# A change to a kernel

A Trainium2 kernel in Tile. Each change is traced through the code before it is run; then its result is given, and at the end why.

## The inputs

From the reference program:

~~~python
D_MODEL = 1024
BATCH = 1
SEQ = 512
DEPTH = 1
N_META = 16
ATT_HEADS = 4
ATT_HEAD_DIM = 64
ATT_V_DIM = 2 * ATT_HEAD_DIM
REC_HEADS = 4
REC_DK = 128
REC_DV = 128
ATT_WIDTH = ATT_HEADS * ATT_V_DIM
REC_WIDTH = REC_HEADS * REC_DV
MIX_WIDTH = ATT_WIDTH + REC_WIDTH
COL_SIZES = (
    ATT_HEADS * 2 * ATT_HEAD_DIM,
    ATT_HEADS * 2 * ATT_HEAD_DIM,
    ATT_WIDTH,
    REC_HEADS * REC_DK,
    REC_HEADS * REC_DK,
    REC_WIDTH,
    REC_WIDTH,
)
IN_COLS = sum(COL_SIZES)
SPLIT_POINTS = tuple(int(v) for v in np.cumsum(COL_SIZES)[:-1])
Q_BLOCK = 128
REC_CHUNK = 64
ROPE_THETA = 10000.0
PEER_HEADS = 8
PEER_QUERY_DIM = 256
N_KEYS = 128
N_EXPERTS = N_KEYS * N_KEYS
PEER_TOPK = 16
PEER_BLOCK = 128
EPS = 1e-6
kernel_name = "hymba_diffattn_hgrn2_peer"
_drawn_inputs = setup_inputs
def setup_inputs(seed: int = 0) -> dict:
    key = jax.random.key(seed)
    ks = jax.random.split(key, 18)
    nrm = jax.random.normal
    f32 = jnp.float32
    return {
        "x": nrm(ks[0], (BATCH, SEQ, D_MODEL), f32),
        "meta_tokens": nrm(ks[1], (N_META, D_MODEL), f32),
        "mix_norm_w": 1.0 + 0.02 * nrm(ks[2], (DEPTH, D_MODEL), f32),
        "w_in": nrm(ks[3], (DEPTH, D_MODEL, IN_COLS), f32) * D_MODEL ** -0.5,
        "rec_lb_logits": 0.5 * nrm(ks[4], (DEPTH + 1, REC_HEADS * REC_DK), f32),
        "rec_norm_w": 1.0 + 0.02 * nrm(ks[5], (DEPTH, REC_HEADS, REC_DV), f32),
        "diff_lambda_q1": 0.1 * nrm(ks[6], (DEPTH, ATT_HEAD_DIM), f32),
        "diff_lambda_k1": 0.1 * nrm(ks[7], (DEPTH, ATT_HEAD_DIM), f32),
        "diff_lambda_q2": 0.1 * nrm(ks[8], (DEPTH, ATT_HEAD_DIM), f32),
        "diff_lambda_k2": 0.1 * nrm(ks[9], (DEPTH, ATT_HEAD_DIM), f32),
        "diff_subln_w": 1.0 + 0.02 * nrm(ks[10], (DEPTH, ATT_V_DIM), f32),
        "w_out": nrm(ks[11], (DEPTH, MIX_WIDTH, D_MODEL), f32) * MIX_WIDTH ** -0.5,
        "ffn_norm_w": 1.0 + 0.02 * nrm(ks[12], (DEPTH, D_MODEL), f32),
        "peer_w_query": nrm(ks[13], (DEPTH, D_MODEL, PEER_HEADS * PEER_QUERY_DIM), f32) * D_MODEL ** -0.5,
        "peer_subkeys": nrm(ks[14], (DEPTH, PEER_HEADS, 2, N_KEYS, PEER_QUERY_DIM // 2), f32) * (PEER_QUERY_DIM // 2) ** -0.5,
        "peer_u": nrm(ks[15], (DEPTH, N_EXPERTS, D_MODEL), f32) * D_MODEL ** -0.5,
        "peer_v": nrm(ks[16], (DEPTH, N_EXPERTS, D_MODEL), f32) * PEER_HEADS ** -0.5,
        "final_norm_w": 1.0 + 0.02 * nrm(ks[17], (D_MODEL,), f32),
    }
def setup_inputs(seed=0):
    import zlib
    import numpy as np
    out = dict(_drawn_inputs(seed))
    spreads = {}
    factors = {'rec_norm_w': 39.647,
     'diff_lambda_q1': 2.709,
     'diff_lambda_k2': 6.442,
     'diff_subln_w': 26.11,
     'final_norm_w': 23.655,
     'ffn_norm_w': 17.73}
    for name, (base, spread) in spreads.items():
        noise = np.random.default_rng([zlib.crc32(name.encode()), seed]).standard_normal(out[name].shape)
        drawn = base * np.exp(spread * noise) if base else spread * noise
        out[name] = __import__('jax').numpy.asarray(drawn.astype(out[name].dtype))
    for name, factor in factors.items():
        out[name] = (out[name] * factor).astype(out[name].dtype)
    return out
~~~

## The kernel

This version passes the check below. Parts that the changes do not touch are left out, as marked.

~~~python
from contextlib import ExitStack
import concourse.bass as bass
import concourse.tile as tile
from concourse import mybir
from concourse.masks import make_identity
from concourse._compat import with_exitstack
F32 = mybir.dt.float32
F32R = mybir.dt.float32r
F16 = mybir.dt.float16
U32 = mybir.dt.uint32
U8 = mybir.dt.uint8
I16 = mybir.dt.int16
AF = mybir.ActivationFunctionType
OP = mybir.AluOpType
AX = mybir.AxisListType
PSUM = bass.MemoryType.PSUM
DRAM = bass.MemoryType.DRAM
P = 128
D = 1024
KC = D // P
NMETA = 16
SEQ = 512
T = NMETA + SEQ
HALF = T // 2
NTB = SEQ // P
NH = 4
NSET = 16
PH = 8
TOPK = 16
NK = 128
EPS = 1e-6
LAM_INIT = 0.2
FMIN = -3.4028234663852886e38
LEVELS = [1, 2, 4, 8, 16, 32, 64]
ND = 3
DTOK = ND * P
SP = 3
GS = 2.0 ** 14
GB = 32
GI = 4
CBLK = [(0, 1, 16), (1, 1, 8), (2, 2, 5), (4, 4, 3), (8, 8, 1)]
NCAND = sum(n * m for _, n, m in CBLK)
RING = 40
HP = 4
RATE = 0.9
DRAIN = 0.3
W2 = 10
LAG = 2
def row_bcast(ap, n, parts=P):
    return bass.AP(tensor=ap.tensor, offset=ap.offset, ap=[[0, parts], [1, n]])
# ... lines 51 to 76 left out
):
    nc = tc.nc
    V, S, G, PE = nc.vector, nc.scalar, nc.gpsimd, nc.tensor
    def dump(name, ap):
        if dbg is not None and name in dbg:
            nc.sync.dma_start(dbg[name], ap)
    persist = ctx.enter_context(tc.tile_pool(name="persist", bufs=1))
    dram = ctx.enter_context(tc.tile_pool(name="dram", bufs=1, space=DRAM))
    h_dram = dram.tile([SEQ, D], F32, name="h_dram")
    g_dram = dram.tile([DTOK // GB, NK, NK, GB], F32, name="g_dram")
    ident = persist.tile([P, P], F32, name="ident")
    make_identity(nc, ident)
    nhalf = persist.tile([P, 32], F32, name="nhalf")
    V.memset(nhalf, -0.5)
    def rstd(dst, ssq, n, width):
        G.tensor_scalar(dst, ssq, 1.0 / n, EPS, op0=OP.mult, op1=OP.add)
        G.tensor_tensor(dst, dst, nhalf[: dst.shape[0], :width], op=OP.pow)
    def split(hi, lo, src, eng=None):
        S.activation(hi, src, AF.Copy)
        (eng or V).tensor_tensor(lo, src, hi.bitcast(F32), op=OP.subtract)
    def mm3(ps, ah, al, bh, bl, first, last):
        PE.matmul(ps, ah, bh, start=first, stop=False)
        PE.matmul(ps, ah, bl, start=False, stop=False)
        PE.matmul(ps, al, bh, start=False, stop=last)
    with ExitStack() as fr:
        rstack = fr.enter_context(ExitStack())
        pa = fr.enter_context(tc.tile_pool(name="pa", bufs=8, space=PSUM))
        pp = pm = pl = psc = pa
        mixp = fr.enter_context(tc.tile_pool(name="mixp", bufs=1, side="right"))
        mixed = mixp.tile([P, NTB, D], F32, name="mixed")
        ssq = mixp.tile([P, NTB, 8], F32, name="ssq")
        rgw = mixp.tile([P, NTB, 512], F32, name="rgw")
        sub8 = mixp.tile([P, P], F32, name="sub8")
        with ExitStack() as pr:
            fc = pr.enter_context(tc.tile_pool(name="fc", bufs=1))
            xp = rstack.enter_context(tc.tile_pool(name="xp", bufs=1, side="right", reuse_waits="tile"))
            wp = rstack.enter_context(tc.tile_pool(name="wp", bufs=2, side="right", reuse_waits="tile"))
            hp_ = pr.enter_context(tc.tile_pool(name="hp", bufs=1))
            tp = pr.enter_context(tc.tile_pool(name="tp", bufs=2))
            hstack = pr.enter_context(ExitStack())
            hg = hstack.enter_context(tc.tile_pool(name="hg", bufs=1, reuse_waits="tile"))
            def w_piece(i):
                wh = wp.tile([P, KC, 256], F32R, name="wh")
                wl = wp.tile([P, KC, 256], F32R, name="wl")
                for s in range(2):
                    ks = slice(s * 4, s * 4 + 4)
                    wr = wp.tile([P, 4, 256], F32, name="wr", bufs=3)
                    nc.sync.dma_start(wr, w_in[i, :, ks])
                    split(wh[:, ks], wl[:, ks], wr)
                return wh, wl
            mw = fc.tile([P, KC], F32, name="mw")
            nc.sync.dma_start(mw, mixw)
            xh = xp.tile([P, KC, T], F32R, name="xh")
            xl = xp.tile([P, KC, T], F32R, name="xl")
            XR = []
            def x_part(kc):
                xr = tp.tile([P, T], F32, name="xr", tag="w2", bufs=W2)
                nc.sync.dma_start(xr, xT[:, kc, :])
                S.activation(xh[:, kc, :], xr, AF.Copy, scale=mw[:, kc : kc + 1])
                V.scalar_tensor_tensor(
                    xl[:, kc, :], xr, mw[:, kc : kc + 1], xh[:, kc, :].bitcast(F32), op0=OP.mult, op1=OP.subtract
                )
                XR.append(xr)
            halves = [(0, HALF), (HALF, T)]
            w_first = [wp.tile([P, KC, 256], F32R, name=n) for n in ("wh", "wl")]
            first = [pp.tile([P, HALF], F32, name="ps_t", tag="pa") for _ in range(4)]
            for kc in range(KC):
                if kc % 2 == 0:
                    wr = wp.tile([P, 4, 256], F32, name="wr", bufs=3)
# ... lines 146 to 155 left out
            def proj_t(w, cb, lo, hi):
                wh, wl = w
                ps = pp.tile([P, hi - lo], F32, name="ps_t", tag="pa")
                for kc in range(KC):
                    cs = slice(cb * P, cb * P + P)
                    mm3(ps, wh[:, kc, cs], wl[:, kc, cs], xh[:, kc, lo:hi], xl[:, kc, lo:hi], kc == 0, kc == KC - 1)
                return ps
            def proj_n(w, lo, hi):
                wh, wl = w
                ps = pp.tile([P, 256], F32, name="ps_n", tag="pa")
                for kc in range(KC):
                    mm3(
                        ps[: hi - lo], xh[:, kc, lo:hi], xl[:, kc, lo:hi], wh[:, kc], wl[:, kc], kc == 0, kc == KC - 1
                    )
                return ps
            def natural(piece0, name, pool):
                dst = pool.tile([P, NTB, 512], F32, name=name)
                dm = pool.tile([NMETA, 512], F32, name=name + "m")
                ws = {}
                steps = []
                def step(i, tb):
                    if i not in ws:
                        ws[i] = w_piece(piece0 + i)
                    cs = slice(i * 256, i * 256 + 256)
                    if tb < NTB:
                        ps = proj_n(ws[i], NMETA + tb * P, NMETA + tb * P + P)
                        S.activation(dst[:, tb, cs], ps, AF.Copy, scale=rv[:, tb : tb + 1])
                    else:
                        ps = proj_n(ws[i], 0, NMETA)
                        S.activation(dm[:, cs], ps[:NMETA], AF.Copy, scale=rv[:NMETA, NTB : NTB + 1])
# ... lines 186 to 188 left out
                return dst, dm, steps
            def run_one(steps):
                if steps:
                    f, *a = steps.pop(0)
                    f(*a)
            Q, QF, KR, FF = [], [], [], []
# ... lines 195 to 202 left out
            ones = fc.tile([P, 1], F32, name="ones")
            V.memset(ones, 1.0)
            pss = pm.tile([P, NTB + 1], F32, name="pss", tag="pa")
# ... lines 206 to 209 left out
            rv = fc.tile([P, NTB + 1], F32, name="rv")
# ... lines 211 to 214 left out
            rb = xp.tile([P, T], F32, name="rb")
            prb = pm.tile([P, 4, P], F32, name="prb", tag="pa")
# ... lines 217 to 219 left out
            prm = pm.tile([P, NMETA], F32, name="prm", tag="pa")
            PE.transpose(prm, rv[:NMETA, NTB : NTB + 1].to_broadcast([NMETA, P]), ident[:NMETA, :NMETA])
            V.tensor_copy(rb[:, :NMETA], prm)
            lg = fc.tile([P, 2, NH], F32, name="lg")
            nc.sync.dma_start(lg, lbl)
            lmx = fc.tile([P, NH], F32, name="lmx")
# ... lines 226 to 231 left out
            lb = fc.tile([P, NH], F32, name="lb")
            V.tensor_tensor(lb, lg[:, 0], lmx, op=OP.mult)
            oml = fc.tile([P, NH], F32, name="oml")
            V.tensor_scalar(oml, lb, -1.0, 1.0, op0=OP.mult, op1=OP.add)
            for pc in range(2):
                for cb in range(2):
                    h = pc * 2 + cb
                    z = tp.tile([P, T], F32, name="zf", tag="w2", bufs=W2)
# ... lines 240 to 246 left out
                    f = hp_.tile([P, T], F32, name=f"f{h}", tag=f"f{h}")
                    S.activation(f, z, AF.Sigmoid)
                    V.tensor_scalar(f, f, oml[:, h : h + 1], lb[:, h : h + 1], op0=OP.mult, op1=OP.add)
                    k = hg.tile([P, T], F32, name=f"k{h}")
# ... lines 251 to 253 left out
            lq = fc.tile([P, 4, 64], F32, name="lq")
            nc.sync.dma_start(lq.rearrange("p a b -> p (a b)"), row_bcast(lqk, 256))
            lsum = fc.tile([P, 2], F32, name="lsum")
            lpr = fc.tile([P, 2, 64], F32, name="lpr")
# ... lines 258 to 260 left out
            lam = fc.tile([P, 1], F32, name="lam")
# ... lines 262 to 265 left out
            recb = fc.tile([P, 512], F32, name="recb")
            nc.sync.dma_start(recb, row_bcast(recw, 512))
            msk = fc.tile([P, 8, P], U8, name="msk")
            for l in range(0, 8, 4):
                mf = tp.tile([P, 4, P], F32, name="mf", tag="w2", bufs=W2)
                nc.sync.dma_start(mf, masks[:, l : l + 4, :])
                G.tensor_copy(msk[:, l : l + 4, :], mf)
            cm = fc.tile([P, P], mybir.dt.bfloat16, name="cm")
            nc.gpsimd.dma_start(cm, cmask)
            idb = fc.tile([P, P], mybir.dt.bfloat16, name="idb")
            V.tensor_copy(idb, ident)
            cosr = xp.tile([P, T], F32, name="cosr")
            sinr = xp.tile([P, T], F32, name="sinr")
# ... lines 279 to 282 left out
            for pc in range(2):
                w = w_piece(2 + pc)
                for cb in range(2):
                    h = pc * 2 + cb
                    ps = proj_t(w, cb, NMETA, T)
                    z = tp.tile([P, T], F32, name="zq", tag="w2", bufs=W2)
                    V.tensor_tensor(z[:, :SEQ], ps, rb[:, NMETA:], op=OP.mult)
                    q = hg.tile([P, SEQ], F32, name=f"q{h}")
                    S.activation(q, z[:, :SEQ], AF.Sigmoid)
                    V.tensor_tensor(q, q, z[:, :SEQ], op=OP.mult)
                    qf = hg.tile([P, SEQ], F32, name=f"qf{h}")
                    V.tensor_tensor(qf, q, FF[h][:, NMETA:], op=OP.mult)
                    Q.append(q)
                    QF.append(qf)
            AT = [hg.tile([P, NTB, P], F32, name=f"at{h}") for h in range(NH)]
            TOT = [(FF[h], NMETA) for h in range(NH)]
            def product(h, l, rhs):
                ps = pl.tile([P, NTB, P], F32, name="ps_l", tag="pa")
                for c in range(NTB):
                    cs = slice(NMETA + c * P, NMETA + c * P + P)
                    PE.matmul(ps[:, c, :], KR[h][:, cs], rhs[:, c * P : c * P + P], start=True, stop=True)
                m = msk[:, l : l + 1, :].to_broadcast([P, NTB, P])
                V.copy_predicated(AT[h], m, ps)
            def level(h, li, L):
                qf, k = QF[h], KR[h]
                tot, off = TOT[h]
                product(h, li + 1, qf)
                nb = SEQ // L
                tr = tot[:, off : off + nb].rearrange("p (b two) -> p b two", two=2)
                qv = qf.rearrange("p (b two l) -> p b two l", two=2, l=L)[:, :, 1, :]
                V.tensor_tensor(qv, qv, tr[:, :, 0:1].to_broadcast([P, nb // 2, L]), op=OP.mult)
                if L < NMETA:
                    ta = tot[:, : off + nb].rearrange("p (b two) -> p b two", two=2)
                    kv = k.rearrange("p (b two l) -> p b two l", two=2, l=L)[:, :, 0, :]
                else:
                    ta = tr
                    kv = k[:, NMETA:].rearrange("p (b two l) -> p b two l", two=2, l=L)[:, :, 0, :]
                n2 = ta.shape[1]
                V.tensor_tensor(kv, kv, ta[:, :, 1:2].to_broadcast([P, n2, L]), op=OP.mult)
                nt = hg.tile([P, n2], F32, name=f"tot{L}", tag=f"tot{L}", bufs=NH)
                V.tensor_tensor(nt, ta[:, :, 0], ta[:, :, 1], op=OP.mult)
                TOT[h] = nt, (NMETA // (2 * L) if L < NMETA else 0)
            vr, vrm, vsteps = natural(4, "vr", hg)
            for h in range(NH):
                G.memset(AT[h], 0.0)
                product(h, 0, Q[h])
            run_one(vsteps)
            for li, L in enumerate(LEVELS):
                for h in range(NH):
                    level(h, li, L)
                    if (li * NH + h) % 3 == 2:
                        run_one(vsteps)
            while vsteps:
                run_one(vsteps)
            va, vam, vsteps = natural(12, "va", hp_)
            def keys(h):
                k = KR[h]
                pk = pm.tile([P, 4, P], F32, name="pk", tag="pa")
                PE.transpose(pk[:NMETA, 0, :], k[:, :NMETA], ident)
                for c in range(NTB - 1):
                    PE.transpose(pk[:, c + 1, :], k[:, NMETA + c * P : NMETA + c * P + P], ident)
                kn = tp.tile([P, 4, P], F32, name="kn", tag="w2", bufs=W2)
                V.tensor_copy(kn[:NMETA, 0], pk[:NMETA, 0])
                S.activation(kn[:, 1:], pk[:, 1:], AF.Copy)
                return kn
            def states(h, kn):
                tot = TOT[h][0]
                pu = pm.tile([P, 4, P], F32, name="pu", tag="pa")
                hs = slice(h * P, h * P + P)
                PE.matmul(pu[:, 0, :], kn[:NMETA, 0, :], vrm[:, hs], start=True, stop=True)
                for c in range(NTB - 1):
                    PE.matmul(pu[:, c + 1, :], kn[:, c + 1, :], vr[:, c, hs], start=True, stop=True)
                st = tp.tile([P, 4, P], F32, name="st", tag="w2", bufs=W2)
                V.tensor_copy(st[:, 0], pu[:, 0])
                for c in range(NTB - 1):
                    V.scalar_tensor_tensor(
                        st[:, c + 1], st[:, c], tot[:, c : c + 1], pu[:, c + 1], op0=OP.mult, op1=OP.add
                    )
                return st
            def outputs(h, st):
                qf = QF[h]
                hs = slice(h * P, h * P + P)
                po = pm.tile([P, NTB, P], F32, name="po", tag="pa")
                for c in range(NTB):
                    PE.matmul(po[:, c, :], AT[h][:, c, :], vr[:, c, hs], start=True, stop=False)
                    PE.matmul(po[:, c, :], qf[:, c * P : c * P + P], st[:, c, :], start=False, stop=True)
                S.activation(mixed[:, :, 512 + h * P : 512 + h * P + P], po, AF.Copy)
                for c in range(NTB):
                    junk2 = tp.tile([P, P], F32, name="junk2", tag="junk2")
                    S.activation(junk2, po[:, c, :], AF.Square, accum_out=ssq[:, c, 4 + h : 5 + h])
            KN, ST = {}, {}
            for n in range(NH + 2):
                if n < NH:
                    KN[n] = keys(n)
                run_one(vsteps)
                if 0 <= n - 1 < NH:
                    ST[n - 1] = states(n - 1, KN.pop(n - 1))
                if n - 2 >= 0:
                    outputs(n - 2, ST.pop(n - 2))
                    run_one(vsteps)
            while vsteps:
                run_one(vsteps)
            hstack.close()
            aqp = pr.enter_context(tc.tile_pool(name="aqp", bufs=1, reuse_waits="tile"))
            AQ, AK = [], []
            for which, lst, lo in ((8, AQ, NMETA), (10, AK, 0)):
                for pc in range(2):
                    w = w_piece(which + pc)
                    for cb in range(2):
                        n = T - lo
                        raw = tp.tile([P, T], F32, name="raw", tag="w2", bufs=W2)
                        segs = [(lo, T)] if n <= 512 else [(0, HALF), (HALF, T)]
                        for a, b in segs:
                            ps = proj_t(w, cb, a, b)
                            S.activation(raw[:, a - lo : b - lo], ps, AF.Copy, scale=0.125 if lo else 1.0)
                        rot = tp.tile([P, T], F32, name="rot", tag="w2", bufs=W2)
                        for g in range(4):
                            src = (g ^ 1) * 32
                            nc.sync.dma_start(rot[g * 32 : g * 32 + 32, :n], raw[src : src + 32, :n])
                        hh = pc * 2 + cb
                        V.tensor_tensor(rot[:, :n], rot[:, :n], sinr[:, lo:], op=OP.mult)
                        if lo:
                            r = aqp.tile([P, 2, SEQ], F32, name=f"aq{hh}")
                            G.memset(r[64:, 0], 0.0)
                            G.memset(r[:64, 1], 0.0)
                            V.tensor_tensor(raw[:, :n], raw[:, :n], cosr[:, lo:], op=OP.mult)
                            for p2 in range(2):
                                r0 = slice(p2 * 64, p2 * 64 + 64)
                                V.tensor_tensor(r[r0, p2], raw[r0, :n], rot[r0, :n], op=OP.add)
                        else:
                            r = hp_.tile([P, T], F32, name=f"ak{hh}", tag=f"f{hh}")
                            V.tensor_tensor(r, raw, cosr, op=OP.mult)
                            V.tensor_tensor(r, r, rot, op=OP.add)
                        lst.append(r)
            def scores(h, tb):
                nk = NMETA + (tb + 1) * P
                segs = [(0, nk)] if nk <= 512 else [(0, HALF), (HALF, T)]
                ls = tp.tile([P, 2], F32, name="ls", tag="ls", bufs=4)
                pr_ = []
                pss = []
                for p2 in range(2):
                    for a, b in segs:
                        ps = psc.tile([P, b - a], F32, name="ps_s", tag="pa")
                        lastseg = b == nk
                        PE.matmul(ps, AQ[h][:, p2, tb * P : tb * P + P], AK[h][:, a:b], start=True, stop=not lastseg)
                        if lastseg:
                            PE.matmul(ps[:, b - a - P :], idb, cm, start=False, stop=True)
                        pss.append(ps)
                ns = len(segs)
                nm = tp.tile([P, 4], F32, name="nm", tag="nm", bufs=4)
                for i, ps in enumerate(pss):
                    V.tensor_reduce(nm[:, i : i + 1], ps, axis=AX.X, op=OP.max, negate=True)
                if ns > 1:
                    V.tensor_tensor(nm[:, 0::2], nm[:, 0::2], nm[:, 1::2], op=OP.min)
                for p2 in range(2):
                    pe = tp.tile([P, T], F32, name="pe", tag="w2", bufs=W2)
                    l2 = tp.tile([P, 2], F32, name="l2", tag="l2", bufs=4) if ns > 1 else None
                    for i, (a, b) in enumerate(segs):
                        S.activation(
                            pe[:, a:b],
                            pss[p2 * ns + i],
                            AF.Exp,
                            bias=nm[:, p2 * ns : p2 * ns + 1],
                            accum_out=(l2[:, i : i + 1] if ns > 1 else ls[:, p2 : p2 + 1]),
                        )
                    if ns > 1:
                        V.tensor_tensor(ls[:, p2 : p2 + 1], l2[:, 0:1], l2[:, 1:2], op=OP.add)
                    pr_.append(pe)
                V.reciprocal(ls, ls)
                V.tensor_tensor(ls[:, 1:2], ls[:, 1:2], lam, op=OP.mult)
                p0, p1 = pr_
                V.tensor_scalar(p1[:, :nk], p1[:, :nk], ls[:, 1:2], None, op0=OP.mult)
                V.scalar_tensor_tensor(p0[:, :nk], p0[:, :nk], ls[:, 0:1], p1[:, :nk], op0=OP.mult, op1=OP.subtract)
                return h, tb, p0
            def turn(h, tb, p0):
                wt = tp.tile([P, NTB, P], F32, name="wt", tag="w2", bufs=W2)
                ptr = pm.tile([P, NTB, P], F32, name="ptr", tag="pa")
                for c in range(tb + 1):
                    PE.transpose(ptr[:, c, :], p0[:, NMETA + c * P : NMETA + c * P + P], ident)
                S.activation(wt[:, : tb + 1], ptr[:, : tb + 1], AF.Copy)
                wtm = tp.tile([NMETA, P], F32, name="wtm", tag="wtm")
                ptm = pl.tile([NMETA, P], F32, name="ptm", tag="pa")
                PE.transpose(ptm, p0[:, :NMETA], ident)
                S.activation(wtm, ptm, AF.Copy)
                return h, tb, wt, wtm
            def mix(h, tb, wt, wtm):
                hs = slice(h * P, h * P + P)
                po = pm.tile([P, P], F32, name="poa", tag="pa")
                PE.matmul(po, wtm, vam[:, hs], start=True, stop=False)
                for c in range(tb + 1):
                    PE.matmul(po, wt[:, c, :], va[:, c, hs], start=False, stop=(c == tb))
                S.activation(mixed[:, tb, hs], po, AF.Copy)
                junk2 = tp.tile([P, P], F32, name="junk2", tag="junk2")
                S.activation(junk2, po, AF.Square, accum_out=ssq[:, tb, h : h + 1])
            wg = {}
            def rg_step(i, tb):
                if i not in wg:
                    wg[i] = w_piece(6 + i)
                cs = slice(i * 256, i * 256 + 256)
                ps = proj_n(wg[i], NMETA + tb * P, NMETA + tb * P + P)
                S.activation(rgw[:, tb, cs], ps, AF.Copy, scale=rv[:, tb : tb + 1])
            def rg_done():
                for tb in range(NTB):
                    sg = tp.tile([P, 512], F32, name="sg", tag="w2", bufs=W2)
                    S.activation(sg, rgw[:, tb], AF.Sigmoid)
                    V.tensor_tensor(sg, sg, recb, op=OP.mult)
                    V.tensor_tensor(rgw[:, tb], sg, rgw[:, tb], op=OP.mult)
            rsteps = [(rg_step, i, tb) for i in range(2) for tb in range(NTB)]
            order = [(h, tb) for tb in range(NTB) for h in range(NH)]
            for _ in range(1):
                run_one(rsteps)
            A, B, F = [], [], []
            M, X, xbn_box = {}, {}, []
            def s1(tb):
                rs = tq.tile([P, 8], F32, name="rs", tag="rs", bufs=NTB)
                rstd(rs, ssq[:, tb], P, 8)
                for h in range(NH):
                    hs = slice(h * P, h * P + P)
                    V.scalar_tensor_tensor(
                        mixed[:, tb, hs], mixed[:, tb, hs], rs[:, h : h + 1], sub8, op0=OP.mult, op1=OP.mult
                    )
                    h2 = slice(512 + h * P, 512 + h * P + P)
                    V.scalar_tensor_tensor(
                        mixed[:, tb, h2], mixed[:, tb, h2], rs[:, 4 + h : 5 + h], rgw[:, tb, hs], op0=OP.mult, op1=OP.mult
                    )
                mh = tq.tile([P, KC, P], F32R, name="mh", tag="mh")
                ml = tq.tile([P, KC, P], F32R, name="ml", tag="ml")
                for g in range(2):
                    pt = pm.tile([P, 4, P], F32, name="pt", tag="pa")
                    for i in range(4):
                        PE.transpose(pt[:, i, :], mixed[:, tb, (g * 4 + i) * P : (g * 4 + i + 1) * P], ident)
                    split(mh[:, g * 4 : g * 4 + 4], ml[:, g * 4 : g * 4 + 4], pt)
                M[tb] = mh, ml
            def s2(tb, s):
                mh, ml = M[tb]
                if s == 0:
                    X[tb] = tq.tile([P, D], F32, name="xn2", tag="xn2")
                    nc.sync.dma_start(X[tb], x[tb * P : tb * P + P, :])
                xn = X[tb]
                cs = slice(s * 512, s * 512 + 512)
                ps = pp.tile([P, 512], F32, name="ps_o", tag="pa")
                for kc in range(KC):
                    mm3(ps, mh[:, kc], ml[:, kc], woh[:, kc, cs], wol[:, kc, cs], kc == 0, kc == KC - 1)
                V.tensor_tensor(xn[:, cs], ps, xn[:, cs], op=OP.add)
                if s == 0:
                    return
                nc.sync.dma_start(h_dram[tb * P : tb * P + P, :], xn)
                hss = tq.tile([P, 2], F32, name="hss", tag="hss")
                xb = xbn_box[0] if tb == SP else tq.tile([P, D], F32, name="xb", tag="xb", bufs=ND)
                S.activation(xb, xn, AF.Square, accum_out=hss[:, 0:1])
                rstd(hss[:, 1:2], hss[:, 0:1], D, 1)
                V.scalar_tensor_tensor(xb, xn, hss[:, 1:2], ffb, op0=OP.mult, op1=OP.mult)
                X[tb] = xb
            def wo_part(kc):
                wr = tq.tile([P, D], F32, name="wor", tag="xb", bufs=ND)
                nc.sync.dma_start(wr, w_out[kc * P : kc * P + P, :])
                split(woh[:, kc], wol[:, kc], wr, G if kc % 2 == 0 else None)
            side = []
            for n, (h, tb) in enumerate(order):
                A.append(scores(h, tb))
                for _ in range([0, 1, 2, 3, 4, 5, 6].count(n)):
                    run_one(rsteps)
                if len(A) > LAG:
                    B.append(turn(*A.pop(0)))
                run_one(F)
                if len(B) > 1:
                    mix(*B.pop(0))
                if n == 6:
                    rg_done()
                    rstack.close()
                    wo = fr.enter_context(tc.tile_pool(name="wo", bufs=1, side="right", reuse_waits="tile"))
                    tq = fr.enter_context(tc.tile_pool(name="tq", bufs=2, side="right", reuse_waits="tile"))
                    ffb = wo.tile([P, D], F32, name="ffb")
                    nc.sync.dma_start(ffb, row_bcast(ffnw, D))
                    woh = wo.tile([P, KC, D], F32R, name="woh")
                    wol = wo.tile([P, KC, D], F32R, name="wol")
                    side += [(wo_part, kc) for kc in range(KC)]
                run_one(side)
                run_one(side)
                if n == 9:
                    F += [(s1, 0), (s2, 0, 0), (s2, 0, 1)]
                if n == 11:
                    F += [(s1, 1), (s2, 1, 0), (s2, 1, 1)]
                if n == 14:
                    F += [(s1, 2), (s2, 2, 0), (s2, 2, 1)]
            while A or B:
                if A:
                    B.append(turn(*A.pop(0)))
                mix(*B.pop(0))
                if len(F) > 2:
                    run_one(F)
            while len(F) > 1:
                run_one(F)
            s1(SP)
            run_one(F)
        xbp = ctx.enter_context(tc.tile_pool(name="xbp", bufs=1, reuse_waits="tile"))
        xbn_ = xbp.tile([P, D], F32, name="xbn")
        xbn_box.append(xbn_)
        xbh = xbp.tile([P, KC, SEQ], F32R, name="xbh")
        xbl = xbp.tile([P, KC, SEQ], F32R, name="xbl")
        pst = ctx.enter_context(tc.tile_pool(name="pst", bufs=2, reuse_waits="tile"))
        def u_piece(src, eng=None):
            r = pst.tile([P, KC, P], F32, name="ur", bufs=3)
            nc.sync.dma_start(r, src)
            h = pst.tile([P, KC, P], F32R, name="uh", bufs=3)
            l = pst.tile([P, KC, P], F32R, name="ul", bufs=3)
            split(h, l, r, eng)
            return h, l
        def s3(tb, xb, pool, tag):
            for g in range(2):
                pt = pool.tile([P, 4, P], F32, name="pt", tag=tag)
                for i in range(4):
                    PE.transpose(pt[:, i, :], xb[:, (g * 4 + i) * P : (g * 4 + i + 1) * P], ident)
                ts = slice(tb * P, tb * P + P)
                split(xbh[:, g * 4 : g * 4 + 4, ts], xbl[:, g * 4 : g * 4 + 4, ts], pt)
        qw_first = u_piece(wq[0], G)
        s2(SP, 0)
        s3(0, X.pop(0), pm, "pa")
        s3(1, X.pop(1), pm, "pa")
        s2(SP, 1)
        s3(2, X.pop(2), pm, "pa")
    ringp = ctx.enter_context(tc.tile_pool(name="ringp", bufs=RING, reuse_waits="tile"))
    ph = ctx.enter_context(tc.tile_pool(name="ph", bufs=2, space=PSUM))
    spp = ctx.enter_context(tc.tile_pool(name="spp", bufs=1))
    pieces = {}
    def h_load(i, eng=None):
        if i < NK and i not in pieces:
            pieces[i] = u_piece(uT[i], eng)
    def h_parts(i, eng=None, n=1):
        h_load(i, eng)
        if eng is not None and i + 1 < RING:
            h_load(i + 1, eng)
        uh, ul = pieces.pop(i)
        ps = ph.tile([P, DTOK], F32, name="ps_h", tag="ph")
        for kc in range(KC):
            mm3(ps, uh[:, kc], ul[:, kc], xbh[:, kc, :DTOK], xbl[:, kc, :DTOK], kc == 0, kc == KC - 1)
            if kc == KC - 1:
                hr = ringp.tile([P, DTOK], F32, name="hr", tag="hr")
                S.activation(hr, ps, AF.Gelu)
                ring.append(hr)
            if (kc + 1) % (KC // n) == 0:
                yield
    exp_idx = spp.tile([P, P], U32, name="exp_idx")
    exp_g = spp.tile([P, P], F32, name="exp_g")
    ring = []
    with ExitStack() as rt:
        rc = rt.enter_context(tc.tile_pool(name="rc", bufs=1))
        qs = rt.enter_context(ExitStack())
        rw = qs.enter_context(tc.tile_pool(name="rq", bufs=2))
        pq = rt.enter_context(tc.tile_pool(name="pq", bufs=2, space=PSUM))
        pg = rt.enter_context(tc.tile_pool(name="pg", bufs=4, space=PSUM))
        skt = rw.tile([P, NSET, NK], F32, name="skt", bufs=1)
        nc.sync.dma_start(skt, sk)
        io16 = rc.tile([P, 16], F16, name="io16")
        io128 = rc.tile([P, P, 4], F16, name="io128")
        io_f = rc.tile([P, P], F32, name="io_f")
        G.iota(io_f, pattern=[[1, P]], base=0, channel_multiplier=0, allow_small_or_imprecise_dtypes=True)
        V.tensor_copy(io16, io_f[:, :16])
        starts = rc.tile([P, 16], I16, name="starts")
        o = 0
        for a0, na, nb in CBLK:
            for a in range(a0, a0 + na):
                G.memset(starts[:, a : a + 1], float(o))
                o += nb
        V.tensor_copy(io128, io_f.unsqueeze(2).to_broadcast([P, P, 4]))
        SVA = rc.tile([P, NTB, NSET, TOPK], F32, name="sva")
        SV = [SVA[:, tb] for tb in range(NTB)]
        SI = [rc.tile([P, NSET, TOPK], U32, name=f"si{tb}") for tb in range(NTB)]
        TSA = rc.tile([P, NTB, PH, TOPK], F32, name="tsa")
        TS = [TSA[:, tb] for tb in range(NTB)]
        TI = [rc.tile([P, PH, TOPK], U32, name=f"ti{tb}") for tb in range(NTB)]
        def top16(vals, n, vdst, idst):
            t = rw.tile([P, n], F32, name="t16", tag=f"t16_{n}")
            V.max(vdst[:, 0:8], vals)
            V.max_index(idst[:, 0:8], vdst[:, 0:8], vals)
            V.match_replace(out=t, in_to_replace=vdst[:, 0:8], in_values=vals, imm_value=FMIN)
            V.max(vdst[:, 8:16], t)
            V.max_index(idst[:, 8:16], vdst[:, 8:16], t)
        for s in range(NSET):
            wh, wl = u_piece(wq[s], G) if s else qw_first
            ps = pq.tile([P, SEQ], F32, name="ps_q", tag="pq")
            parts = [slice(0, 256), slice(256, SEQ)] if s == 0 else [slice(0, SEQ)]
            for part in parts:
                if part.start:
                    s3(SP, X.pop(SP), pg, "pg")
                for kc in range(KC):
                    mm3(ps[:, part], wh[:, kc], wl[:, kc], xbh[:, kc, part], xbl[:, kc, part], kc == 0, kc == KC - 1)
            qT = rw.tile([P, SEQ], F32, name="qT")
            S.activation(qT, ps, AF.Copy)
            pss = pg.tile([P, NTB, NK], F32, name="pss", tag="pg")
            for tb in range(NTB):
                PE.matmul(pss[:, tb, :], qT[:, tb * P : tb * P + P], skt[:, s, :], start=True, stop=True)
            for tb in range(NTB):
                top16(pss[:, tb, :], NK, SV[tb][:, s, :], SI[tb][:, s, :])
            if s % 2 == 1:
                hh = s // 2
                cand = rw.tile([P, NTB, NCAND], F32, name="cand")
                o = 0
                for a0, na, nb in CBLK:
                    G.tensor_tensor(
                        cand[:, :, o : o + na * nb].rearrange("p t (a b) -> p t a b", b=nb),
                        SVA[:, :, s - 1, a0 : a0 + na].unsqueeze(3).to_broadcast([P, NTB, na, nb]),
                        SVA[:, :, s, :nb].unsqueeze(2).to_broadcast([P, NTB, na, nb]),
                        op=OP.add,
                    )
                    o += na * nb
                for tb in range(NTB):
                    top16(cand[:, tb], NCAND, TS[tb][:, hh, :], TI[tb][:, hh, :])
        qs.close()
        rw = rt.enter_context(tc.tile_pool(name="rg", bufs=2, reuse_waits="tile"))
        steps = (None for i in range(RING) for _ in h_parts(i, G, HP))
        def run_ahead(n):
            for _ in range(n):
                next(steps, None)
        def route(tb):
            idx = []
            def pick(which, sel, op, key, table, dt):
                eq = rw.tile([P, PH * TOPK, TOPK], dt, name="eq", tag="eq", bufs=1)
                full = [P, PH * TOPK, TOPK]
                S.activation(eq, sel.rearrange("p h k -> p (h k)").unsqueeze(2).to_broadcast(full), AF.Copy)
                V.tensor_tensor(eq, eq, key.unsqueeze(1).to_broadcast(full), op=op)
                eqh = eq.rearrange("p (h k) a -> p h k a", h=PH)
                V.tensor_tensor(eqh, eqh, table.unsqueeze(2).to_broadcast([P, PH, TOPK, TOPK]), op=OP.mult)
                for w in (8, 4, 2):
                    V.tensor_tensor(eq[:, :, :w], eq[:, :, :w], eq[:, :, w : 2 * w], op=OP.add)
                ix = rw.tile([P, PH, TOPK], U32 if dt == I16 else F32, name=f"ix{which}")
                V.tensor_tensor(ix.rearrange("p h k -> p (h k)"), eq[:, :, 0], eq[:, :, 1], op=OP.add)
                return ix
            comb = rw.tile([P, PH, TOPK], I16, name="comb", bufs=1)
            step = rw.tile([P, PH, TOPK], I16, name="step", bufs=1)
            V.scalar_tensor_tensor(
                comb, SI[tb][:, 0::2, :], 64.0, starts.unsqueeze(1).to_broadcast([P, PH, TOPK]), op0=OP.mult, op1=OP.add
            )
            V.tensor_copy(step[:, :, 0:1], comb[:, :, 0:1])
            V.tensor_tensor(step[:, :, 1:], comb[:, :, 1:], comb[:, :, :-1], op=OP.subtract)
            both = pick(0, TI[tb], OP.is_ge, starts, step, I16)
            k1 = rw.tile([P, PH, TOPK], U32, name="k1", bufs=1)
            V.tensor_scalar(k1, both, 6, None, op0=OP.logical_shift_right)
            V.tensor_scalar(both, both, 63, None, op0=OP.bitwise_and)
            ixa = rw.tile([P, PH, TOPK], F32, name="ixa")
            V.tensor_copy(ixa, k1)
            rank = rw.tile([P, PH, TOPK], F16, name="rank", bufs=1)
            V.tensor_tensor(rank, TI[tb], both, op=OP.subtract)
            sif = rw.tile([P, PH, TOPK], F16, name="sif", bufs=1)
            V.tensor_copy(sif, SI[tb][:, 1::2, :])
            idx = [ixa, pick(1, rank, OP.is_equal, io16, sif, F16)]
            if tb == SP:
                V.scalar_tensor_tensor(
                    exp_idx, idx[0].rearrange("p h k -> p (h k)"), float(NK), idx[1].rearrange("p h k -> p (h k)"),
                    op0=OP.mult, op1=OP.add,
                )
                dump("exp_idx", exp_idx)
                dump("exp_g", exp_g)
                return None
            ptp = pg.tile([P, 4, P], F32, name="ptp", tag="pg")
            for i, t in enumerate((idx[0], idx[1], gh[:, tb], TS[tb])):
                PE.transpose(ptp[:, i, :], t.rearrange("p h k -> p (h k)"), ident)
            pmj = rw.tile([P, 4, P], F16, name="pmj")
            S.activation(pmj, ptp, AF.Copy)
            return pmj
        def gates4(pmj, t0, stg, c0):
            oh = rw.tile([P, 4, P, 4], F16, name="oh", bufs=3)
            pgt = pg.tile([P, 4, P], F32, name="pgt", tag="pg")
            tq4 = slice(t0, t0 + 4)
            V.tensor_tensor(
                oh[:, :2],
                io128.unsqueeze(1).to_broadcast([P, 2, P, 4]),
                pmj[:, :2, tq4].unsqueeze(2).to_broadcast([P, 2, P, 4]),
                op=OP.is_equal,
            )
            V.tensor_tensor(
                oh[:, 2:],
                oh[:, 0:1].to_broadcast([P, 2, P, 4]),
                pmj[:, 2:, tq4].unsqueeze(2).to_broadcast([P, 2, P, 4]),
                op=OP.mult,
            )
            for q in range(4):
                PE.matmul(pgt[:, q, :], oh[:, 1, :, q], oh[:, 2, :, q], start=True, stop=False)
                PE.matmul(pgt[:, q, :], oh[:, 1, :, q], oh[:, 3, :, q], start=False, stop=True)
            S.activation(stg[:, :, c0 : c0 + 4].rearrange("p i t -> p t i"), pgt, AF.Copy)
        fl = "p t h k -> p (t h) k"
        mx = rc.tile([P, NTB * PH], F32, name="mx")
        V.tensor_copy(mx, TSA[:, :, :, 0].rearrange("p t h -> p (t h)"))
        g3 = TSA.rearrange(fl)
# ... lines 767 to 770 left out
        V.tensor_tensor(g3, g3, mx.unsqueeze(2).to_broadcast([P, NTB * PH, TOPK]), op=OP.mult)
        V.tensor_copy(exp_g, TS[SP].rearrange("p h k -> p (h k)"))
        gh16 = rw.tile([P, ND, PH, TOPK], F16, name="gh16", bufs=1)
        gh = rw.tile([P, ND, PH, TOPK], F32, name="gh", bufs=1)
# ... lines 775 to 777 left out
        V.tensor_tensor(TSA[:, :ND], TSA[:, :ND], gh, op=OP.subtract)
        route(SP)
        run_ahead(4 * HP)
        nxt = route(0)
        run_ahead(3 * HP)
        acc_ = 0.0
        for tb in range(ND):
            pmj = nxt
            for g0 in range(0, P, GB):
                stg = rw.tile([P, NK, GB], F32, name="stg", bufs=2)
# ... lines 788 to 798 left out
    with ExitStack() as dn:
        dp = dn.enter_context(tc.tile_pool(name="dp", bufs=2))
        gp = dn.enter_context(tc.tile_pool(name="gp", bufs=4))
        py = dn.enter_context(tc.tile_pool(name="py", bufs=1, space=PSUM))
        Y = [[py.tile([P, 512], F32, name=f"y{t}_{s}") for s in range(2)] for t in range(ND)]
        acc = dp.tile([P, D], F32, name="acc", bufs=1)
        hid = dp.tile([P, P], F32, name="hid", bufs=1)
        def u_unit(k):
            ug = gp.tile([P, D], F32, name="ug", tag="gath")
# ... lines 808 to 810 left out
            jk = gp.tile([P, D], F32, name="jk", bufs=1)
# ... lines 812 to 818 left out
        def v_unit(k):
            vg = gp.tile([P, D], F32, name="vg", tag="gath")
            G.indirect_dma_start(
                out=vg, out_offset=None, in_=v, in_offset=bass.IndirectOffsetOnAxis(ap=exp_idx[:, k : k + 1], axis=0)
            )
            if k == 0:
                V.tensor_scalar(acc, vg, hid[:, 0:1], None, op0=OP.mult)
            else:
                V.scalar_tensor_tensor(acc, vg, hid[:, k : k + 1], acc, op0=OP.mult, op1=OP.add)
# ... lines 828 to 835 left out
        def load_h(tb, tag):
            hx = (dp if tag == "vr" else gp).tile([P, D], F32, name="hx", tag=tag, bufs=3 if tag == "vr" else None)
            nc.sync.dma_start(hx, h_dram[tb * P : tb * P + P, :])
            return hx
        halves = [slice(0, 512), slice(512, D)]
        def finish1(hx, addends):
            sq = gp.tile([P, D], F32, name="jk", bufs=1)
            fs = dp.tile([P, 4], F32, name="fs", bufs=3)
            for r, (cs, (ap, sc)) in enumerate(zip(halves, addends)):
                V.scalar_tensor_tensor(hx[:, cs], ap, sc, hx[:, cs], op0=OP.mult, op1=OP.add)
                S.activation(sq[:, cs], hx[:, cs], AF.Square, accum_out=fs[:, r : r + 1])
            G.tensor_tensor(fs[:, 2:3], fs[:, 0:1], fs[:, 1:2], op=OP.add)
            rstd(fs[:, 3:4], fs[:, 2:3], D, 1)
            return fs
        def finish2(tb, hx, fs):
            for cs, q in zip(halves, (nc.sync, nc.scalar)):
                V.scalar_tensor_tensor(hx[:, cs], hx[:, cs], fs[:, 3:4], fnb[:, cs], op0=OP.mult, op1=OP.mult)
                q.dma_start(out[tb * P : tb * P + P, cs], hx[:, cs])
        dn.enter_context(tc.manual_schedule(engines={mybir.EngineType.DVE}))
        last = []
        for i in range(NK):
            hr = ring.pop(0)
            if i == NK - 6:
                fnb = gp.tile([P, D], F32, name="fnb", tag="gath")
                nc.sync.dma_start(fnb, row_bcast(finw, D))
                hx = load_h(SP, "gath")
            if i == NK - 4:
                fs = finish1(hx, [(acc[:, cs], 1.0) for cs in halves])
            if i == NK - 2:
                finish2(SP, hx, fs)
            if i % GI == 0:
                gsl = dp.tile([P, DTOK // GB, GI, GB], F32, name="gsl", bufs=2)
                nc.sync.dma_start(gsl, g_dram[:, :, i : i + GI, :].rearrange("g j i t -> j g i t"))
            vr_ = dp.tile([P, D], F32, name="vr", tag="vr", bufs=3)
            nc.sync.dma_start(vr_, v[i * P : i * P + P, :])
            vh = dp.tile([P, D], F32R, name="vh")
            vl = dp.tile([P, D], F32R, name="vl")
# ... lines 873 to 875 left out
            wh = dp.tile([P, DTOK], F32R, name="wh")
            wl = dp.tile([P, DTOK], F32R, name="wl")
# ... lines 878 to 892 left out
            goal = min(len(units), int(round(wsum * len(units) / (NK - RING + DRAIN * (RING - 7)))))
            while done < goal:
                units[done][0](units[done][1])
                done += 1
        H = [load_h(t, "vr") for t in range(ND)]
        R = []
# ... lines 899 to 939 left out
def kernel(**inputs):
# ... lines 941 to 946 left out
    for name, a in _layout(inputs).items():
        arrays[f"in_{name}_dram"] = a
        args[name] = nc.dram_tensor(
            f"in_{name}_dram", a.shape, mybir.dt.from_np(a.dtype), kind="ExternalInput"
        ).ap()
    o = nc.dram_tensor("out_0_dram", (SEQ, D), F32, kind="ExternalOutput").ap()
# ... lines 953 to 957 left out
~~~

## The check

Each version is built for the chip and then run in the instruction-level simulator with its race detector on. The run must end, and the outputs must be finite and agree with the reference within bounds. A version can fail by a data race, a semaphore race, a deadlock, NaN or inf, wrong values, a read of memory that it has not written, or a refusal by the build. The simulator fills memory that was never written with NaN and refuses most reads of bytes that still belong to an earlier tile. Tile gives a tile its slot at its first write; tiles of one tag take their slots in the order in which the code first writes them, while other ready work may be reordered; a deadlock over slots is found when the kernel is built.

## Change 1, to the kernel above

~~~diff
--- before.py
+++ after.py
@@ -540,14 +540,14 @@
             side = []
             for n, (h, tb) in enumerate(order):
                 A.append(scores(h, tb))
-                for _ in range([0, 1, 2, 3, 4, 5, 6].count(n)):
+                for _ in range([0, 1, 2, 4, 6, 7, 8].count(n)):
                     run_one(rsteps)
                 if len(A) > LAG:
                     B.append(turn(*A.pop(0)))
                 run_one(F)
                 if len(B) > 1:
                     mix(*B.pop(0))
-                if n == 6:
+                if n == 11:
                     rg_done()
                     rstack.close()
                     wo = fr.enter_context(tc.tile_pool(name="wo", bufs=1, side="right", reuse_waits="tile"))
@@ -559,9 +559,9 @@
                     side += [(wo_part, kc) for kc in range(KC)]
                 run_one(side)
                 run_one(side)
-                if n == 9:
+                if n == 11:
                     F += [(s1, 0), (s2, 0, 0), (s2, 0, 1)]
-                if n == 11:
+                if n == 13:
                     F += [(s1, 1), (s2, 1, 0), (s2, 1, 1)]
                 if n == 14:
                     F += [(s1, 2), (s2, 2, 0), (s2, 2, 1)]
~~~

### Trace

1. The diff, hunk by hunk.
- Hunk 1a: the `rsteps` trips move from n = 0..6 to n = 0,1,2,4,6,7,8. Touches `rgw`, `wp` tags wh/wl/wr, PSUM tag "pa".
- Hunk 1b: `rg_done`, `rstack.close()`, pools `wo`/`tq`, `ffb`, `woh`, `wol` and the `side` fill move from n = 6 to n = 11.
- Hunk 2: the F push for tb 0 moves 9→11, for tb 1 11→13; tb 2 stays at 14. Touches the trace order of `s1`/`s2` against `mix` (`mixed`, `ssq`) and `wo_part` (`woh`, `wol`), and tags mh, ml, xn2, xb.

2. `rsteps`. There are 2×4 = 8 steps. One runs before the loop, seven run at n = 0,1,2,4,6,7,8. All eight are traced by n = 8, before `rg_done` and `rstack.close()` at n = 11. `rgw` is fully written when `rg_done` reads it, and `xh`/`xl`/`wp` are still open.

3. Names. At n = 11 the block creates `tq`, `woh`, `wol`, `ffb`; F is filled later in the same trip, after that trip's `run_one(F)`. The first F step runs at n = 12, so every name exists by then.

4. `side` schedule. Two `run_one(side)` per trip, starting at n = 11: kc 0,1 at n = 11; kc 2,3 at n = 12; kc 4,5 at n = 13; kc 6,7 at n = 14. In the passing code this was n = 6..9, complete before the first `s2` at n = 11.

5. F schedule. `run_one(F)` stands above both `run_one(side)` calls in the loop body.
- n = 12: `s1(0)`.
- n = 13: `s2(0,0)`; then tb 1 is pushed.
- n = 14: `s2(0,1)`; then tb 2 is pushed.
- n = 15: `s1(1)`.
- Drain, three trips: `s2(1,0)`, `s2(1,1)`, `s1(2)`; then `s2(2,0)`, `s1(SP)`, `s2(2,1)`.

6. Does `s1(tb)` read `mixed`/`ssq` before `mix` writes them? With LAG = 2, `turn(order[n-2])` runs at trip n and `mix(order[n-3])` at trip n ≥ 3, after `run_one(F)`. `s1(0)` at n = 12 needs order[0..3], mixed by n = 6. `s1(1)` at n = 15 needs order[4..7], mixed by n = 10. `s1(2)` in the drain needs order[8..11], mixed by n = 14. `s1(SP)` follows the last drain `mix` of order[15]. Each read has its writer ahead of it.

7. Does `s2` read `woh`/`wol` before they are written? The reader:
`for kc in range(KC): mm3(ps, mh[:, kc], ml[:, kc], woh[:, kc, cs], wol[:, kc, cs], ...)`.
The only writer is `split(woh[:, kc], wol[:, kc], wr, ...)` in `wo_part`.
- When `s2(0,0)` is traced at n = 13, only kc 0..3 have been traced (n = 11, 12). It reads `woh[:, 4..7, 0:512]` and `wol[:, 4..7, 0:512]`, which have no earlier write under those names.
- When `s2(0,1)` is traced at n = 14, kc 0..5 are written; kc 6,7, columns 512:1024, are not.

Dependencies follow trace order, so the later `split` calls for kc 4..7 come after these matmuls as write-after-read and must wait for them. The matmul for kc = 4 therefore runs on unwritten bytes on every schedule.

8. What do those bytes hold? `woh` and `wol` are each 8×1024×4 = 32 KiB per partition, already given slots by the kc 0 write. The pool `wo` opens with `side="right"` straight after `rstack.close()` frees `xp` and `wp`, also on the right side: `xh`, `xl` 2×16896 B, `rb`/`cosr`/`sinr` 3×2112 B, wh/wl 4×8192 B, wr 3×4096 B, in total 33792 + 6336 + 32768 + 12288 = 85184 B. `wo` needs 4096 + 65536 = 69632 B, so it most likely lands on those freed, written tiles. The read meets bytes of an earlier tile, which the simulator refuses.

9. Slot deadlock at build? Tag "xb" has bufs = 3. First-write order: wor0..5, then at n = 14 `xb` of tb 0, then wor6, wor7. wor4's split waits on the `s2(0,0)` matmuls, which need only kc 0..3 splits, `s1(0)` and a "pa" bank. `xb0` takes a slot freed by an earlier wor; it stays live until `s3(0)`, leaving two slots for wor6, wor7, whose splits wait only on `s2(0,1)` matmuls that need no xb slot. Later xb1 and xb2 fill the three slots as before. Tags mh/ml (bufs 2): `s1(2)` follows `s2(0,1)`, and `s1(SP)` follows `s2(1,1)`, so slots are released by earlier readers. xn2 alternates likewise. No cycle appears.

10. Space. No tile is added; `xp`/`wp` live longer but close before `wo`/`tq` open, so the peak is unchanged. The writer of `sub8` lies in left-out lines, and the diff does not touch it.

11. Weighing. The build should succeed. The first fault is the `s2(0,0)` matmul reading `woh[:, 4, 0:512]` before `wo_part(4)`, certain on every schedule. It should be reported as a read of unwritten or foreign bytes, ahead of any NaN or wrong value in `h_dram` rows 0..127. Forecast: failure of kind G.

Verdict before the run: it reads memory that it has not written, or goes out of bounds (chance of passing: 2 in 100).

### Result

The version read memory that it had not written, or went out of bounds.

~~~text
RuntimeError: Attempt to read data for sbuf tensor woh_2710 (id: 290) accessed memory that's potentially conflicting with
  - wr_2098 (line 123, id: 203)
  - wr_2324 (line 123, id: 232)
~~~

## Trying a fix

Step 7 names this fault and step 8 its form: `woh_2710` (id 290) is read where `wr_2098` and `wr_2324` (ids 203, 232) still own the bytes. All eight `wo_part` calls must precede `s2(0,0)`; four per trip suffice and keep every moved line.

~~~diff
--- before.py
+++ after.py
@@ -560,4 +560,6 @@
                 run_one(side)
                 run_one(side)
+                run_one(side)
+                run_one(side)
                 if n == 11:
                     F += [(s1, 0), (s2, 0, 0), (s2, 0, 1)]
~~~

Four `run_one(side)` calls trace kc 0 to 3 at n = 11 and kc 4 to 7 at n = 12, before `s2(0,0)` at n = 13. Further calls find `side` empty. No tile or byte is added, and all eight `wor` tiles now precede the first `xb`, as in the passing kernel. The remaining risk is a slot cycle or a second fault in the later order of `mix` and `s1`, which seems small. Chance of passing: 92 in 100.

The patched version passed the check.

The run confirms that with kc 0..7 traced at n = 11 and 12 the fault is gone, and that the forecast's slot cycle or second fault did not appear; the patched version was not run on a chip. The patch cures the fault: `s2(0,0)` now waits for the splits it needs. It keeps every line of the change, and gives up the spread of `wo_part` over four trips. Pushing tb 0 into F at `n == 13` would be another place.

## Why change 1 failed

The deciding rule is Tile's: dependencies follow trace order, so a write traced later cannot feed an earlier read. In the original kernel `side` was filled at `n == 6`, so the splits were traced at n = 6..9, and the push of tb 0 at `n == 9` put `s2(0,0)` at n = 11.

A chip would likewise be harmed (not run): stale bytes of earlier tiles, among them `w_in` data, would serve as `w_out`, corrupting `h_dram` rows 0..127.

The trace in hindsight. Step 7 decided it, using the schedules of steps 4 and 5, which recount correctly. Step 8's sums, 85184 B and 69632 B, also hold.

One claim in step 9 is false: the wor6 and wor7 splits "wait only on `s2(0,1)` matmuls". They write all 1024 columns of kc 6 and 7, so they also wait on the `s2(0,0)` matmuls that read columns 0:512. No cycle follows from that.

Step 8 guessed where `wo` lands, and the message bears the guess out: it names the earlier tiles `wr_2098` and `wr_2324`. The failing run also bears out step 9's conclusion for that version, and shows that the space weighed in step 10 suffices, since the build found no deadlock and no lack of space. The patched version draws all eight `wor` tiles before the first `xb`, so the mixed order weighed in step 9 no longer arises.

To carry over. When a change moves the trips at which a queue of load steps is filled or run, or the trip of a step that reads what they load, tabulate per trip which slices have been traced, and check that a consumer looping over all slices is traced after the last one. Take account of where each `run_one` stands inside the loop body.
